# A change to a kernel

A Trainium2 kernel in Tile. Each change is traced through the code before it is run; then its result is given, and at the end why.

## The inputs

From the reference program:

~~~python
D_MODEL = 1024
BATCH = 1
SEQ = 1024
DEPTH = 1
MEM_LEN = 256
RMS_EPS = 1e-6
SB_HEADS = 16
SB_HEAD_DIM = 64
SB_WIDTH = SB_HEADS * SB_HEAD_DIM
SB_BLOCK = 128
SSM_EXPAND = 2
SSM_INNER = SSM_EXPAND * D_MODEL
SSM_HEAD_DIM = 64
SSM_HEADS = SSM_INNER // SSM_HEAD_DIM
SSM_GROUPS = 4
SSM_STATE = 128
SSM_CONV = 4
SSM_CHUNK = 128
SSM_CONV_DIM = SSM_INNER + 2 * SSM_GROUPS * SSM_STATE
XA_HEADS = 4
XA_HEAD_DIM = D_MODEL // XA_HEADS
FFN_HIDDEN = ((8 * D_MODEL + 767) // 768) * 256
IN_SIZES = (SB_WIDTH, SB_WIDTH, SB_WIDTH, SSM_INNER, SSM_CONV_DIM, SSM_HEADS, D_MODEL, D_MODEL)
IN_WIDTH = 3 * SB_WIDTH + SSM_INNER + SSM_CONV_DIM + SSM_HEADS + 2 * D_MODEL
kernel_name = "hybrid_stickbreak_ssd_gated_block"
_drawn_inputs = setup_inputs
def setup_inputs(seed: int = 0) -> dict:
    key = jax.random.key(seed)
    ks = jax.random.split(key, 32)
    f32 = jnp.float32
    def dense(k, shape, fan_in):
        return jax.random.normal(k, shape, f32) * (fan_in ** -0.5)
    def gain(k, shape):
        return 1.0 + 0.02 * jax.random.normal(k, shape, f32)
    dt0 = jnp.exp(jax.random.uniform(ks[5], (DEPTH, SSM_HEADS), f32,
                                     minval=math.log(1e-3), maxval=math.log(1e-1)))
    dt_bias = dt0 + jnp.log(-jnp.expm1(-dt0))
    a_log = jnp.log(jax.random.uniform(ks[6], (DEPTH, SSM_HEADS), f32, minval=1.0, maxval=16.0))
    return {
        "x": jax.random.normal(ks[0], (BATCH, SEQ, D_MODEL), f32),
        "mem": jax.random.normal(ks[1], (BATCH, MEM_LEN, D_MODEL), f32),
        "g_pre_mix": gain(ks[2], (DEPTH, D_MODEL)),
        "w_in": dense(ks[3], (DEPTH, D_MODEL, IN_WIDTH), D_MODEL),
        "conv_w": dense(ks[4], (DEPTH, SSM_CONV, SSM_CONV_DIM), SSM_CONV),
        "conv_b": 0.01 * jax.random.normal(ks[7], (DEPTH, SSM_CONV_DIM), f32),
        "dt_bias": dt_bias,
        "a_log": a_log,
        "d_skip": 1.0 + 0.1 * jax.random.normal(ks[8], (DEPTH, SSM_HEADS), f32),
        "g_ssm_norm": gain(ks[9], (DEPTH, SSM_INNER)),
        "w_br_att": dense(ks[10], (DEPTH, SB_WIDTH, D_MODEL), SB_WIDTH),
        "w_br_ssm": dense(ks[11], (DEPTH, SSM_INNER, D_MODEL), SSM_INNER),
        "w_mix_out": dense(ks[12], (DEPTH, D_MODEL, D_MODEL), D_MODEL),
        "g_post_mix": gain(ks[13], (DEPTH, D_MODEL)),
        "g_pre_xa": gain(ks[14], (DEPTH, D_MODEL)),
        "g_mem": gain(ks[15], (DEPTH, D_MODEL)),
        "w_xq": dense(ks[16], (DEPTH, D_MODEL, D_MODEL), D_MODEL),
        "w_xkv": dense(ks[17], (DEPTH, D_MODEL, 2 * D_MODEL), D_MODEL),
        "w_xo": dense(ks[18], (DEPTH, D_MODEL, D_MODEL), D_MODEL),
        "g_post_xa": gain(ks[19], (DEPTH, D_MODEL)),
        "g_pre_ffn": gain(ks[20], (DEPTH, D_MODEL)),
        "w_gu": dense(ks[21], (DEPTH, D_MODEL, 2 * FFN_HIDDEN), D_MODEL),
        "w_down": dense(ks[22], (DEPTH, FFN_HIDDEN, D_MODEL), FFN_HIDDEN),
        "g_post_ffn": gain(ks[23], (DEPTH, D_MODEL)),
    }
def setup_inputs(seed=0):
    import zlib
    import numpy as np
    out = dict(_drawn_inputs(seed))
    spreads = {}
    factors = {'conv_b': 6.044,
     'g_ssm_norm': 4.316,
     'g_post_mix': 3.446,
     'g_pre_xa': 4.465,
     'g_mem': 3.002,
     'g_post_xa': 12.957,
     'g_pre_ffn': 11.753,
     'g_post_ffn': 23.603}
    for name, (base, spread) in spreads.items():
        noise = np.random.default_rng([zlib.crc32(name.encode()), seed]).standard_normal(out[name].shape)
        drawn = base * np.exp(spread * noise) if base else spread * noise
        out[name] = __import__('jax').numpy.asarray(drawn.astype(out[name].dtype))
    for name, factor in factors.items():
        out[name] = (out[name] * factor).astype(out[name].dtype)
    return out
~~~

## The kernel

This version passes the check below. Parts that the changes do not touch are left out, as marked.

~~~python
from contextlib import ExitStack
import concourse.bass as bass
import concourse.tile as tile
from concourse import mybir
from concourse.masks import make_identity
from concourse._compat import with_exitstack
F32 = mybir.dt.float32
F32R = mybir.dt.float32r
BF16 = mybir.dt.bfloat16
AF = mybir.ActivationFunctionType
ALU = mybir.AluOpType
PSUM = bass.MemoryType.PSUM
DRAM = bass.MemoryType.DRAM
P = 128
S = 1024
D = 1024
KT = D // P
NCH = S // P
HALF = 512
EPS = 1e-6
C_Q, C_K, C_V, C_Z = 0, 1024, 2048, 3072
C_X, C_DT, C_GA = 5120, 8192, 8224
NH, HD = 16, 64
NG, GH = 4, 8
FFN = 2816
NF = FFN // P
ML = 256
FILL_LEFT, FILL_RIGHT = 96, 224
BIG, FAR = 3.0e38, -(2.0 ** 120)
@with_exitstack
def hybrid_block(ctx, tc, a, out, dbg=None):
    nc = tc.nc
    V, A, G, T = nc.vector, nc.scalar, nc.gpsimd, nc.tensor
    def pool(stack, name, bufs=1, space=None, side=None):
        kw = {} if space is None else {"space": space}
        if side is not None:
            kw["side"] = side
        if space is not DRAM:
            kw["reuse_waits"] = "tile"
        return stack.enter_context(tc.tile_pool(name=name, bufs=bufs, **kw))
    uid = [0]
    def mk(pl, shape, dt, tag, bufs=None):
        uid[0] += 1
        kw = {} if bufs is None else {"bufs": bufs}
        return pl.tile(shape, dt, tag=tag, name=f"{tag}_{uid[0]}", **kw)
    dram = pool(ctx, "scratch", 1, DRAM)
    def scr(name, shape, dt=F32):
        return dram.tile(shape, dt, tag=name, name=name)
    x_in, w_in = a["x"][0], a["w_in"][0]
    xs_d = [scr(f"xs_d{g}", [S, HALF]) for g in range(NG)]
    zs_d = scr("zs_d", [S, 2048])
    bf_d = scr("bf_d", [NG, P, S])
# ... lines 53 to 58 stand in the diff
    key_d = scr("key_d", [2, 32, S])
    end_d = scr("end_d", [1, NCH, 32])
    dt_d = scr("dt_d", [32, S])
    hb_d = [scr(f"hb_d{i}", [P, 4, HALF]) for i in range(2)]
    kT_d = scr("kT_d", [P, KT, ML])
    vx_d = scr("vx_d", [ML, D])
    gu_d = scr("gu_d", [FFN, S])
    x2_d = scr("x2_d", [S, D])
    x3_d = scr("x3_d", [S, D])
    u_d = scr("u_d", [4, P, HALF])
    dts_d = scr("dts_d", [2, P, S // 4])
    turn = [0]
    def hi_sb(o, i, eng=None):
        if eng is None:
            turn[0] += 1
            eng = "pa"[turn[0] % 2]
        if eng == "p":
            G.tensor_scalar(o, i, 1.0, 0.0, ALU.mult, ALU.add)
        elif eng == "v":
            V.tensor_copy(o, i)
        else:
            A.activation(o, i, AF.Copy)
    def lo_of(o, i, hi, eng=V):
        eng.tensor_tensor(o, i, hi.bitcast(F32), ALU.subtract)
    def mm3(ps, sh, sl, mh, ml, start, stop):
        first = T.matmul(ps, sh, mh, start=start, stop=False)
        T.matmul(ps, sh, ml, start=False, stop=False)
        T.matmul(ps, sl, mh, start=False, stop=stop)
        return first
    def load_split(wp, src, shape, rb=3, eng=None):
        raw = mk(wp, shape, F32, "wraw", bufs=rb)
        nc.sync.dma_start(raw, src)
        hi = mk(wp, shape, F32R, "whi")
        lo = mk(wp, shape, F32R, "wlo")
        hi_sb(hi, raw, eng)
        lo_of(lo, raw, hi)
        return hi, lo
    def colblock(w, c0, n=P):
        return w[:, c0:c0 + n].rearrange("(k p) f -> p k f", p=P)
    cp = pool(ctx, "const")
    ident = mk(cp, [P, P], F32, "ident")
    make_identity(nc, ident)
    rows = {"conv_b": 0, "g_ssm_norm": 24}
    prmT = mk(cp, [P, 256], F32, "prmT")
    def columns(pp, tag, sp, stag):
        both = mk(sp, [P, 4, P], F32, stag)
        prm = [both[:, i] for i in range(2)]
        G.memset(both[:, 0:2], 0.0)
        nc.sync.dma_start(prm[0][0:96, :], a["conv_w"][0].rearrange("t (f p) -> (t f) p", p=P))
        for nm, n in (("conv_b", 24), ("g_ssm_norm", 16)):
            nc.sync.dma_start(prm[1][rows[nm]:rows[nm] + n, :], a[nm][0].rearrange("(f p) -> f p", p=P))
        for i, t in enumerate(prm):
            ps = mk(pp, [P, 4, P], F32, tag)[:, 0]
            T.transpose(ps, t, ident)
            A.activation(prmT[:, i * P:(i + 1) * P], ps, AF.Copy)
        nc.sync.dma_start(dsk, a["d_skip"][0].partition_broadcast(P))
    def pcol(nm, k):
        c = P + rows[nm] + k
        return prmT[:, c:c + 1]
    def cw(t, f):
        return prmT[:, t * 24 + f:t * 24 + f + 1]
    dsk = mk(cp, [P, 32], F32, "dsk")
    mhalf = mk(cp, [P, 1], F32, "mhalf")
    G.memset(mhalf, -0.5)
    mone = mk(cp, [P, 1], F32, "mone")
    G.memset(mone, -1.0)
    warm = mk(cp, [P, 1], F32, "warm")
    A.activation(warm, mone, AF.Square)
    stats = pool(ctx, "stats", 16)
    def filler(name, bytes_, side=None):
        mk(pool(ctx, name, side=side), [P, bytes_ // 4], F32, name)
    filler("fill_l", FILL_LEFT)
    filler("fill_r", FILL_RIGHT, "right")
    def rstd_of(ms):
        r = mk(stats, [P, 1], F32, "rstd")
        G.tensor_scalar(r, ms, EPS, None, ALU.add)
        G.tensor_tensor(r, r, mhalf, ALU.pow)
        return r
    def pre_norm(psp, xt, yt, gbc, outs):
        ms = mk(stats, [P, 1], F32, "ms")
        A.activation(yt, xt, AF.Square, scale=D ** -0.5, accum_out=ms)
        V.scalar_tensor_tensor(yt, xt, rstd_of(ms), gbc, ALU.mult, ALU.mult)
        for kh, (hi, lo) in enumerate(outs):
# ... lines 142 to 145 left out
            V.tensor_tensor(lo, pt, hi.bitcast(F32), ALU.subtract)
# ... lines 147 to 150 left out
    def winograd_weights(rawp, sfp, swp, loads, pool_ops=0):
# ... lines 152 to 159 left out
        G.tensor_tensor(s2, s1, a11, ALU.subtract)
        G.tensor_tensor(s3, a11, a21, ALU.subtract)
        G.tensor_tensor(s4, a12, s2, ALU.subtract)
# ... lines 163 to 166 left out
        for i, t in enumerate((a11, s1, s2, a12, s3, s4, a22)):
            w = both[i][:, 0], both[i][:, 1]
            on_pool = i < pool_ops
            hi_sb(w[0], t, "p" if on_pool else "a")
            lo_of(w[1], t, w[0], G if on_pool else V)
# ... lines 172 to 181 left out
    def winograd_pair(psp, ws, hb, y):
# ... lines 183 to 197 left out
        acc3(pa_, wa22, hb["t4"], False, True)
        return pa_
    HB = ("b11", "b21", "b22", "t1")
    HT = ("t2", "t3", "t4")
    LATE_GATES = 4
    with ExitStack() as pa:
# ... lines 204 to 214 left out
        def block(rp, r0, c0):
            ts = []
            for j in range(2):
                t = mk(rp, [P, 2, HALF], F32, "zr")
                nc.sync.dma_start(t, w_in[r0 + j * 256:r0 + (j + 1) * 256, c0:c0 + HALF].rearrange("(k p) f -> p k f", p=P))
# ... lines 220 to 223 left out
        def product(ps, ts, nm, first, last):
            bh, bl = hb[nm]
            def step(k):
                def run():
# ... lines 228 to 230 left out
                    hi_sb(wh, raw, "a")
                    lo_of(wl, raw, wh)
# ... lines 233 to 247 left out
        with ExitStack() as p1:
# ... lines 249 to 268 left out
            hi_sb(wdh, wd, "p")
            lo_of(wdl, wd, wdh, G)
# ... lines 271 to 281 left out
            def put(nm, c, t, eng=V):
                hi, lo = (x[:, :, c * P:(c + 1) * P] for x in hb[nm])
                A.activation(hi, t, AF.Copy)
                eng.tensor_tensor(lo, t, hi.bitcast(F32), ALU.subtract)
                return hi, lo
            def dt_raw(c, q):
                du = mk(mt4, [32, P], F32, "du")
                pdt = mk(psp, [P, HALF], F32, "pdt", bufs=1)
# ... lines 290 to 294 left out
            def first_half(c):
                q = []
                for kh, nm in enumerate(("b11", "b21")):
                    q.append(put(nm, c, turned(xts[c], kh)))
                return lambda: dt_raw(c, q)
            def second_half(c):
# ... lines 301 to 303 left out
                t1, t2, t3, t4_ = [mk(tt, [P, 4, P], F32, "tc") for _ in range(4)]
                A.activation(t3, x12, AF.Copy)
                V.tensor_tensor(t1, x12, b11[0], ALU.subtract)
                V.tensor_tensor(t1, t1, b11[1], ALU.subtract)
                q12 = [mk(bt, [P, 4, P], F32R, n) for n in ("b12h", "b12l")]
                hi_sb(q12[0], t3, "a")
                lo_of(q12[1], t3, q12[0], G)
                for i in range(2):
                    nc.sync.dma_start(hb_d[i][:, :, cs], q12[i].bitcast(F32))
                V.tensor_tensor(t3, x22, t3, ALU.subtract)
                V.tensor_tensor(t2, x22, t1, ALU.subtract)
                q22 = put("b22", c, x22)
                put("t1", c, t1, G)
                V.tensor_tensor(t4_, b21[0], t2, ALU.subtract)
# ... lines 318 to 320 left out
                put("t4", c, t4_, G)
                return lambda: dt_raw(c + 4, (q12, q22))
            def v_out(c, i, x, to):
                A.activation(to, x, AF.Copy)
                nc.sync.dma_start(v_d[1 + c * P:1 + (c + 1) * P, i * HALF:(i + 1) * HALF], to)
# ... lines 326 to 337 left out
            def ahead(c0, out_, keep):
                st = {}
                def load():
                    st["w"] = block(rv, 0, c0), block(rv, 512, c0)
                def open_():
                    st["ps"] = [mk(psa, [P, HALF], F32, "ma") for _ in range(4)]
# ... lines 344 to 373 left out
            for i, s in enumerate(steps_v + steps_z):
# ... lines 375 to 386 left out
        with ExitStack() as p1:
# ... lines 388 to 394 left out
            for i in range(2):
                nc.sync.dma_start(v_d[0:1, i * HALF:(i + 1) * HALF], zrow[0:1])
# ... lines 397 to 403 left out
            def put_v(c, i, x):
                vt = mk(op, [P, S], F32, "zo")[:, 0:HALF]
                A.activation(vt, x, AF.Copy)
                nc.sync.dma_start(v_d[1 + c * P:1 + (c + 1) * P, i * HALF:(i + 1) * HALF], vt)
            def dt_chain():
                QT = S // 4
                aneg, dtb = [mk(cp, [P, 1], F32, n) for n in ("aneg", "dtb")]
                rooms = [mk(kp, [P, HALF], F32, "zk") for _ in range(4)]
# ... lines 412 to 447 left out
                for j, t in enumerate((dtf, acs)):
# ... lines 449 to 452 left out
                tied(V.tensor_tensor(key, keep, acs, ALU.subtract))
                for (src, dst), (hi, lo) in zip(((acs, sum_d), (key, key_d)), ((u, e), (rc, q_))):
                    hi, lo = hi.bitcast(F32R), lo.bitcast(F32R)
                    V.tensor_copy(hi, src)
                    lo_of(lo, src, hi)
                    for j, t in enumerate((hi, lo)):
# ... lines 459 to 461 left out
            def token_major(j, c0, put, i0, early=False, beside=()):
                beside = iter(beside)
                bb = ((psa, "ma"), (psb, "mb"))[::1 if j % 2 == 0 else -1]
                def bank(x):
                    pl, tag = bb[x]
                    return [mk(pl, [P, HALF], F32, tag) for _ in range(4)]
# ... lines 468 to 470 left out
                def times(*args):
                    for f in product(*args):
                        f()
                        next(beside, None)
                if not early:
                    b11_, b21_, b22_, b12_ = block(rv, 0, c0), block(rp, 0, c0 + HALF), block(rp, 512, c0 + HALF), block(rv, 512, c0)
                    pa_ = bank(0)
                    times(pa_, b11_, "b11", True, False)
                else:
                    b21_, b22_, b11_, b12_ = block(rp, 0, c0 + HALF), block(rp, 512, c0 + HALF), block(rv, 0, c0), block(rv, 512, c0)
                    u = us[j]
                    if u is None:
                        u = [mk(zu, [P, HALF], F32, "zu") for _ in range(4)]
                        for c in range(4):
                            nc.sync.dma_start(u[c], u_d[c])
                s1 = [mk(rp, [P, 2, HALF], F32, "zr") for _ in range(2)]
# ... lines 487 to 489 left out
                both(lambda q: E_.tensor_tensor(s3[q], b11_[q], b21_[q], ALU.subtract))
                s2 = b11_
                both(lambda q: E_.tensor_tensor(s2[q], s1[q], b11_[q], ALU.subtract))
                if not early:
                    u = copied(pa_)
                pb_ = bank(1)
                times(pb_, s2, "t2", True, True)
                if not early:
                    times(pa_, b12_, "b21", False, True)
                s4 = b12_
                both(lambda q: G.tensor_tensor(s4[q], b12_[q], s2[q], ALU.subtract))
                for c in range(4):
                    V.tensor_tensor(u[c], u[c], pb_[c], ALU.add)
                pb_ = bank(1)
                times(pb_, s1, "t1", True, False)
                if not early:
                    for c in range(4):
                        put(c, i0, pa_[c])
                pa_ = bank(0)
                times(pa_, s3, "t3", True, False)
                w = []
                for c in range(4):
                    w.append(mk(kp, [P, HALF], F32, "zk"))
                    V.tensor_tensor(w[c], u[c], pb_[c], ALU.add)
                times(pb_, s4, "b22", False, True)
                for c in range(4):
                    V.tensor_tensor(w[c], w[c], pa_[c], ALU.add)
                    put(c + 4, i0 + 1, w[c])
                times(pa_, b22_, "t4", False, True)
                for c in range(4):
                    x = mk(kp, [P, HALF], F32, "zk")
                    V.tensor_tensor(x, u[c], pb_[c], ALU.add)
                    put(c + 4, i0, x)
                for c in range(4):
                    V.tensor_tensor(u[c], u[c], pa_[c], ALU.add)
                    put(c, i0 + 1, u[c])
            token_major(0, C_V, put_v, 0, True)
            token_major(1, C_Z, put_z, 0, True, dt_chain())
            token_major(2, C_Z + 2 * HALF, put_z, 2)
        pz.close()
        ph = ExitStack()
        dtp = pool(ph, "dtp", side="right")
        dtm = mk(dtp, [P, NCH, 32], F32, "dtm")
        acm = mk(dtp, [P, NCH, 32], F32, "acm")
        eam = mk(dtp, [P, NCH, 32], F32, "eam")
        wm = mk(dtp, [P, NCH, 32], F32, "wm")
        cdm = mk(dtp, [P, NCH, 32], F32, "cdm")
        with ExitStack() as p1:
            rp = pool(p1, "xraw", 3, side="right")
            sfp = pool(p1, "xsf", 3, side="right"), pool(p1, "xsf4", 1, side="right")
            swp = pool(p1, "xsw", 9)
            t4 = pool(p1, "t4b", 6)
            t2 = pool(p1, "t2c", 2)
            dts = mk(pool(p1, "dts"), [P, 2, S // 4], F32, "dts")
            psp = pool(p1, "psx0", 6, PSUM)
            ps1 = pool(p1, "ps1b", 2, PSUM)
            def adjacent(c0):
                def loads(r, kh):
                    yield r.rearrange("p k b f -> p k (b f)"), w_in[kh * 512:(kh + 1) * 512, c0:c0 + 2 * P].rearrange("(k p) f -> p k f", p=P)
                return loads
            pend = []
            def tail(f, acc):
                dst = xs_d[f // 4][:, (f % 4) * P:(f % 4 + 1) * P] if f < 16 else bt_d[f - 16]
                for half in range(2):
                    pt = mk(ps1, [P, HALF], F32, "tr")
                    for c in range(4):
                        cc = half * 4 + c
                        T.transpose(pt[:, c * P:(c + 1) * P], acc[:, cc * P:(cc + 1) * P], ident)
                    st = mk(t2, [P, HALF], F32, "b2")
                    A.activation(st, pt, AF.Copy)
                    nc.sync.dma_start(dst[half * HALF:(half + 1) * HALF].rearrange("(c p) f -> p c f", p=P),
                                      st.rearrange("p (c f) -> p c f", f=P))
            def conv(f, y):
                acc = mk(t4, [P, S], F32, "b4")
                A.activation(acc, y, AF.Identity, scale=cw(3, f), bias=pcol("conv_b", f))
                for sh in (1, 2, 3):
                    V.scalar_tensor_tensor(acc[:, sh:], y[:, :S - sh], cw(3 - sh, f), acc[:, sh:], ALU.mult, ALU.add)
                A.activation(y, acc, AF.Sigmoid)
                V.tensor_tensor(acc, acc, y, ALU.mult)
                if 16 <= f < 20:
                    nc.sync.dma_start(bf_d[f - 16], acc)
                if f >= 20:
                    nc.sync.dma_start(cf_d[f - 20], acc)
                else:
                    pend.append((f, acc))
# ... lines 575 to 581 stand in the diff
                p = winograd_pair(psp, ws, hb, ys)
                while pend:
                    tail(*pend.pop(0))
# ... lines 585 to 590 stand in the diff
            order = [t[2] for t in sorted(order, key=lambda t: t[:2])]
            order.remove(gts[-1])
            order.append(gts[-1])
            def dt_columns():
                for i, dst in enumerate((dtm, acm)):
                    src = dts[:, i]
                    ps = mk(ps1, [P, HALF], F32, "tr")
                    for j in range(2):
                        T.transpose(ps[:, j * P:(j + 1) * P], src[:, j * P:(j + 1) * P], ident)
                        V.tensor_copy(dst.rearrange("p (q j) h -> p j q h", j=2)[:, j],
                                      ps[:, j * P:(j + 1) * P].rearrange("p (q h) -> p q h", h=32))
                nc.sync.dma_start(end_d, acm[P - 1:P])
                nc.sync.dma_start(cdm, end_d[0].partition_broadcast(P))
                A.activation(eam, acm, AF.Exp)
                V.tensor_tensor(wm, cdm, acm, ALU.subtract)
                A.activation(wm, wm, AF.Exp)
                V.tensor_tensor(wm, wm, dtm, ALU.mult)
# ... lines 608 to 617 stand in the diff
            for i in range(2):
                nc.sync.dma_start(b12[i].bitcast(F32), hb_d[i])
            quarters = [[hb["b11"], b12], [hb["b21"], hb["b22"]]]
            def hT(k, half):
                return tuple(t[:, k % 4, :] for t in quarters[k // 4][half])
        pa2.close()
        with ExitStack() as p2:
            wp = pool(p2, "w2", 2, side="right")
            vp = pool(p2, "vp", 2, side="right")
            t2 = pool(p2, "t2b", 2, side="right")
            cb_ = pool(p2, "cst2", 1, side="right")
            bp = pool(p2, "beta", 4, side="right")
            wt = pool(p2, "wt", 4, side="right")
            qk = pool(p2, "qk", 4, side="right")
            psm = pool(p2, "psm", 2, PSUM)
            psc = pool(p2, "psc", 3, PSUM)
            pst = pool(p2, "pst", 2, PSUM)
            psv = pool(p2, "psv", 1, PSUM)
            mask = mk(cb_, [P, S], BF16, "mask")
            V.memset(mask, 0.0)
            G.affine_select(mask[:, S - P:], mask[:, S - P:], [[-1, P]], ALU.is_gt, 1.0, base=0, channel_multiplier=1)
            marks = []
            PIN = 8
            FQ = 1
            def dense(c0, evac):
                st = {}
                def first():
                    st["w"] = load_split(wp, colblock(w_in, c0), [P, KT, P], 1)
                def part(half, kk):
                    def run():
                        if kk == 0:
                            st["ps"] = mk(psm, [P, HALF], F32, "mm")
                        whi, wlo = st["w"]
                        for k in range(kk * FQ, kk * FQ + FQ):
                            ins = mm3(st["ps"], whi[:, k, :], wlo[:, k, :], *hT(k, half), k == 0, k == KT - 1)
                            if k == kk * FQ and len(marks) >= PIN:
                                issue_behind(ins, marks[-PIN])
                        if kk == KT // FQ - 1:
                            evac(st["ps"], half)
                    return run
                return [first] + [part(half, kk) for half in range(2) for kk in range(KT // FQ)]
            heads = {}
            def qk_proj(hp):
                for j in range(2):
                    heads[2 * hp + j] = {}
                def ev_q(ps, half):
                    sl = slice(half * HALF, (half + 1) * HALF)
                    for j in range(2):
                        hd = heads[2 * hp + j]
                        if half == 0:
                            hd["q"] = mk(qk, [P, S], F32R, "qs")
                        pj = ps[j * HD:(j + 1) * HD]
                        q = hd["q"]
                        A.activation(q[0:HD, sl], pj, AF.Copy)
                        V.tensor_tensor(q[HD:P, sl], pj, q[0:HD, sl].bitcast(F32), ALU.subtract)
                def ev_k(ps, half):
                    sl = slice(half * HALF, (half + 1) * HALF)
                    for j in range(2):
                        hd = heads[2 * hp + j]
                        if half == 0:
                            hd["kh"] = mk(qk, [P, S], F32R, "kh")
                            hd["kl"] = mk(qk, [P, S], F32R, "kl")
                        pj = ps[j * HD:(j + 1) * HD]
                        kh, kl = hd["kh"], hd["kl"]
                        A.activation(kh[0:HD, sl], pj, AF.Copy)
                        V.tensor_tensor(kl[0:HD, sl], pj, kh[0:HD, sl].bitcast(F32), ALU.subtract)
                        nc.sync.dma_start(kh[HD:P, sl].bitcast(F32), kh[0:HD, sl].bitcast(F32))
                        nc.sync.dma_start(kl[HD:P, sl].bitcast(F32), kl[0:HD, sl].bitcast(F32))
                return dense(C_Q + hp * P, ev_q), dense(C_K + hp * P, ev_k)
            def gate_proj(gi):
                def ev(ps, half):
                    gt = mk(t2, [P, HALF], F32, "gt")
# ... lines 690 to 714 stand in the diff
                    ns_.append(nt)
                    for s0 in range(0, L, HALF):
                        s1 = min(L, s0 + HALF)
                        ps = mk(psc, [P, HALF], F32, "sc")[:, :s1 - s0]
                        T.matmul(ps, hd["q"][:, b * P:(b + 1) * P], hd["kh"][:, s0:s1], start=True, stop=False)
                        marks.append(T.matmul(ps, hd["q"][:, b * P:(b + 1) * P], hd["kl"][:, s0:s1], start=False, stop=True))
                        A.activation(nt[:, s0:s1], ps, AF.Sigmoid, scale=-(HD ** -0.5))
                    V.tensor_tensor_scan(nt[:, 0:L][:, ::-1], nt[:, 0:L][:, ::-1], mask[:, S - L:][:, ::-1], 1.0, ALU.mult, ALU.max)
                return run
            ots = {}
            LAG = 3
            def values(h, half, ns_):
                st = {}
                ni = 4 * (half + 1)
                def tr(i):
                    t0 = max(0, i - 4 * half)
                    pt = mk(pst, [P, HALF], F32, "tr")
                    for tb in range(t0, 4):
                        T.transpose(pt[:, tb * P:(tb + 1) * P], ns_[tb][:, i * P:(i + 1) * P], ident)
                    wh = mk(wt, [P, HALF], F32R, "wth")
                    wl = mk(wt, [P, HALF], F32R, "wtl")
                    A.activation(wh[:, t0 * P:], pt[:, t0 * P:], AF.Identity, bias=mone)
                    V.scalar_tensor_tensor(wl[:, t0 * P:], pt[:, t0 * P:], -1.0, wh[:, t0 * P:].bitcast(F32), ALU.add, ALU.subtract)
                    st[i] = (wh, wl, t0 * P)
                def av(i):
                    if i == 0:
                        st["po"] = mk(psv, [P, HALF], F32, "av")
                    po, vt = st["po"], heads[h]["v"]
                    wh, wl, off = st[i]
                    T.matmul(po[:, off:], vt[:, i, :], wh[:, off:], start=i == 0, stop=False)
                    marks.append(T.matmul(po[:, off:], vt[:, i, :], wl[:, off:], start=False, stop=i == ni - 1))
                    if i == ni - 1:
                        hp, j = h // 2, h % 2
                        if (hp, half) not in ots:
                            ots[hp, half] = mk(t2, [P, HALF], F32, "oT")
                        o = ots[hp, half]
                        tmp = mk(t2, [P, HALF], F32, "gt")[0:HD]
                        A.activation(tmp, po[HD:P], AF.Copy)
                        V.tensor_tensor(o[j * HD:(j + 1) * HD], po[0:HD], tmp, ALU.add)
                        if j == 1:
                            nc.sync.dma_start(o_d[hp * P:(hp + 1) * P, half * HALF:(half + 1) * HALF], o)
                def step(i):
                    def run():
                        if i < ni:
                            tr(i)
                        if i >= LAG:
                            av(i - LAG)
                    return run
                return [step(i) for i in range(ni + LAG)]
            def interleave(*lists):
                items = []
                for n, (l, a0, a1) in enumerate(lists):
                    for i, f in enumerate(l):
                        items.append((a0 + (a1 - a0) * (i + 0.5) / len(l), n, f))
                for _, _, f in sorted(items, key=lambda t: t[:2]):
                    f()
            def qk_quanta(hp):
                if hp >= NH // 2:
                    return [[]] * 4
                q, k = qk_proj(hp)
                n = KT // FQ + 1
                return [q[:n], q[n:] + k[:1], k[1:n], k[n:]]
            for q in qk_quanta(0):
                for f in q:
                    f()
            NM = 2 * NH
            ns_ = {m: [] for m in range(NM)}
            nxt = qk_quanta(1)
            interleave(([scores(0, 0, tb, ns_[0]) for tb in range(4)], 0, 0.7), (nxt[0], 0, 1))
            late = [f for gi in range(16 - LATE_GATES, 16) for f in gate_proj(gi)]
            for m in range(NM):
                h, half = m // 2, m % 2
                hp, r = m // 4, m % 4
                s1 = [scores((m + 1) // 2, (m + 1) % 2, tb, ns_[m + 1]) for tb in range(4)] if m + 1 < NM else []
                if r == 3:
                    nxt = qk_quanta(hp + 2)
                dn = nxt[(r + 1) % 4]
                if m >= NM - 5:
                    n = -(-len(late) // (NM - m))
                    dn, late = late[:n], late[n:]
                interleave((values(h, half, ns_[m]), 0, 1), (s1, 0, 0.7), (dn, 0, 1))
    accp = pool(ctx, "a8", 4)
    acc_ = [mk(accp, [P, 2, S], F32, "a8") for _ in range(4)]
    acc = [acc_[f // 2][:, f % 2, :] for f in range(KT)]
    with ExitStack() as p3:
# ... lines 800 to 802 left out
        t4 = pool(p3, "s4p", 3)
# ... lines 804 to 809 left out
        def bc(t, c, g, n=HD):
            return t[:, c, g * GH:(g + 1) * GH].unsqueeze(2).to_broadcast([P, GH, n])
        def v3(t, n=HD):
# ... lines 813 to 828 left out
        G.affine_select(u, u, [[0, 4], [1, P]], ALU.is_gt, 0.0, base=0, channel_multiplier=-1)
# ... lines 830 to 832 left out
        def open_four(g, q):
# ... lines 834 to 838 left out
            bfm = d["bfm"] = mk(sm, [P, HALF], F32, "bfm", bufs=1)
            nc.sync.dma_start(bfm, bf_d[g][:, cols])
            cfm = d["cfm"] = mk(sm, [P, HALF], F32, "cfm", bufs=1)
            nc.sync.dma_start(cfm, cf_d[g][:, cols])
            btm = mk(sm, [P, 4, P], F32, "btm", bufs=1)
# ... lines 844 to 846 left out
            hi_sb(bh, btm, "a")
            lo_of(bl, btm, bh)
            ch = d["ch"] = mk(sm, [P, HALF], F32R, "ch")
            cl = d["cl"] = mk(sm, [P, HALF], F32R, "cl")
            hi_sb(ch, cfm, "a")
            lo_of(cl, cfm, ch)
            pm = mk(ps, [P, 4, P], F32, "dec", bufs=2)
# ... lines 854 to 859 left out
        def prep(n):
            g, c = divmod(n, NCH)
# ... lines 862 to 875 left out
            seg = d["seg"] = mk(t4, [P, GH, P], F32, "s4")
            for j in range(2):
                hs = slice(4 * j, 4 * j + 4)
                pe = mk(ps, [P, 4, P], F32, "dec", bufs=2)
# ... lines 880 to 883 left out
            if c < NCH - 1:
# ... lines 885 to 887 left out
                xwh = d["xwh"] = mk(t2, [P, HALF], F32R, "s2r", bufs=4)
                xwl = d["xwl"] = mk(t2, [P, HALF], F32R, "s2r", bufs=4)
                hi_sb(xwh, xw, "a")
                lo_of(xwl, xw, xwh)
        def states(n):
            g, c = divmod(n, NCH)
            d, gd = chk[n], grp[g]
            if c == NCH - 1:
# ... lines 896 to 907 left out
            hi_sb(sth, state, "a")
            lo_of(stl, state, sth)
            gd["st", c + 1] = (sth, stl)
        def outp(n):
            g, c = divmod(n, NCH)
# ... lines 913 to 918 left out
            G.tensor_tensor(v3(y), v3(xs), dsk[:, g * GH:(g + 1) * GH].unsqueeze(2).to_broadcast([P, GH, HD]), ALU.mult)
# ... lines 920 to 926 left out
            for h in range(GH - 1, -1, -1):
                hs = slice(max(0, h * HD - 32), (h + 1) * HD)
# ... lines 929 to 933 left out
            junk = mk(t2, [P, HALF], BF16, "junk", bufs=1)
# ... lines 935 to 938 left out
        def flip(n):
            g, c = divmod(n, NCH)
# ... lines 941 to 952 left out
            V.tensor_tensor(gd["ol", half][:, :, sl], pt, oh.bitcast(F32), ALU.subtract)
# ... lines 954 to 956 left out
        def branch_load(g, fh, kk):
# ... lines 958 to 963 left out
            for j in range(2):
# ... lines 965 to 967 left out
                V.scalar_tensor_tensor(w[:, k, 1], raw[:, j], gain, w[:, k, 0].bitcast(F32), ALU.mult, ALU.subtract)
        def branch(g, half, f):
# ... lines 970 to 973 left out
            pb = mk(ps, [P, HALF], F32, "mm", bufs=2)
# ... lines 975 to 986 left out
        def memory(m):
# ... lines 988 to 992 left out
            for kh in range(2):
                pt = mk(ps, [P, 4, P], F32, "mm", bufs=2)
# ... lines 995 to 998 left out
                V.tensor_tensor(mlo[:, ks, cs], pt, mh[:, ks, cs].bitcast(F32), ALU.subtract)
        def mem_quanta():
            st = {"n": 0}
            def two_loads(src, k):
# ... lines 1003 to 1009 left out
                hi_sb(hi, raw, "a")
                lo_of(lo, raw, hi)
# ... lines 1012 to 1016 left out
            def kpart(f, q):
                def run():
                    if q == 0:
                        st["p"] = mk(ps, [P, HALF], F32, "mm", bufs=2)
# ... lines 1021 to 1035 left out
            def vpart(n, kk, m):
                def run():
                    if kk == 0:
                        st["pv", m] = mk(ps, [P, HALF], F32, "mm", bufs=2)
# ... lines 1040 to 1055 left out
            for i, ps_ in enumerate(parts):
# ... lines 1057 to 1069 left out
        NN = NG * NCH
        loads = {}
        for g in range(NG):
            for i, (fh, kk) in enumerate(((0, 0), (0, 1), (1, 0), (1, 1))):
                loads.setdefault(g * NCH + AHEAD + 3 + i, []).append((g, fh, kk))
        todo = []
        for n in range(-AHEAD, NN + 4):
# ... lines 1077 to 1081 left out
            if todo and todo[0][0] <= n:
                todo.pop(0)[1]()
# ... lines 1084 to 1089 left out
            if todo and todo[0][0] <= n:
                todo.pop(0)[1]()
            if 0 <= n - 2 < NN:
                flip(n - 2)
                if (n - 2) % 4 == 3:
                    g, c = divmod(n - 2, NCH)
                    fs = list(range(KT)) if c == 3 else list(range(4, KT)) + list(range(4))
                    todo += [(n + 2, lambda g=g, hf_=c // 4, f=f: branch(g, hf_, f)) for f in fs]
        for t in todo:
            t[1]()
    ph.close()
    def big_weight(wb, w, npool=0):
        wh, wl = [], []
        for k in range(KT):
            raw = mk(wb, [P, D], F32, "wraw", bufs=2)
            nc.sync.dma_start(raw, w[k * P:(k + 1) * P, :])
            both = mk(wb, [P, 2, D], F32R, f"bw{k}", bufs=1)
            wh.append(both[:, 0, :])
            wl.append(both[:, 1, :])
            hi_sb(wh[k], raw, "p" if k < npool else None)
            lo_of(wl[k], raw, wh[k], G if k < npool else V)
# ... lines 1111 to 1113 left out
    with ExitStack() as p4:
# ... lines 1115 to 1119 left out
        def branch_weights(f):
            both = mk(wp, [P, 2, KT, P], F32R, f"both{f % 2}")
            raw = mk(wp, [P, KT, P], F32, "wraw", bufs=2)
            nc.sync.dma_start(raw, colblock(a["w_br_att"][0], f * P))
            hi_sb(both[:, 0], raw, None if f else "a")
            lo_of(both[:, 1], raw, both[:, 0])
# ... lines 1126 to 1128 left out
        for k in range(KT):
            oh.append(mk(op, [P, S], F32R, f"oh{k}"))
            ol.append(mk(op, [P, S], F32R, f"ol{k}"))
            for half in range(2):
# ... lines 1133 to 1135 left out
                hi_sb(oh[k][:, sl], t, "a")
                lo_of(ol[k][:, sl], t, oh[k][:, sl])
# ... lines 1138 to 1156 left out
    def out_proj(half, act, w, t4, psp, x_src, x_dst, gpost, gpre, nxt):
        wh, wl = w
        for ci in range(4):
            c = half * 4 + ci
            cs = slice(ci * P, (ci + 1) * P)
            xt = mk(t4, [P, D], F32, "x4")
# ... lines 1163 to 1169 left out
            yt = mk(t4, [P, D], F32, "x4")
# ... lines 1171 to 1182 left out
    t4 = pool(xt4, "t4x", 3)
    psx = ExitStack()
    psp = pool(psx, "psx", 2, PSUM)
    def quad(pl, tag):
        return [tuple(mk(pl, [P, 4, HALF], F32R, tag) for _ in range(2)) for _ in range(2)]
    def wq_load(rawp, tag, src, rb=None, eng=None):
# ... lines 1189 to 1192 left out
        hi_sb(hi, raw, eng)
        lo_of(lo, raw, hi)
# ... lines 1195 to 1206 left out
    with ExitStack() as q1:
# ... lines 1208 to 1210 left out
        for half in range(2):
            sl = slice(half * HALF, (half + 1) * HALF)
            mg.append(quad(h2, "h2"))
            for k in range(KT):
                hi, lo = mg[half][k // 4]
                hi_sb(hi[:, k % 4, :], acc[k][:, sl], "a")
                lo_of(lo[:, k % 4, :], acc[k][:, sl], hi[:, k % 4, :])
        hx = [quad(accp, "a8")]
        out_proj(0, mg[0], wmix, t4, psp, x_in, x2_d, gpost, gpre, hx[0])
        hx.append(quad(h2, "h2"))
        out_proj(1, mg[1], wmix, t4, psp, x_in, x2_d, gpost, gpre, hx[1])
# ... lines 1222 to 1225 left out
    with ExitStack() as q2:
# ... lines 1227 to 1240 left out
        for f in range(KT):
            held[f] = wqs[f] if f < 2 else wq_load(t4, "x4", colblock(a["w_xq"][0], f * P))
# ... lines 1243 to 1248 left out
        def soft(half, h):
            pt = prob[half, h] = mk(prp, [P, 4, ML], F32, "prob")
            mx = mk(stats, [P, 4], F32, "mx", bufs=4)
            sm_ = mk(stats, [P, 4], F32, "sm", bufs=4)
# ... lines 1253 to 1264 left out
        def turn_(half, h):
            for mt in range(2):
# ... lines 1267 to 1271 left out
                V.tensor_tensor(lo, pt, hi.bitcast(F32), ALU.subtract)
                pT[half, h, mt] = hi, lo
        def mix(half, h, out):
            for d in range(2):
# ... lines 1276 to 1281 left out
                V.tensor_tensor(lo[:, kk % 4, :], po, hi[:, kk % 4, :].bitcast(F32), ALU.subtract)
# ... lines 1283 to 1287 left out
        for m in range(2):
            t = mk(t4, [P, D], F32, "x4")
# ... lines 1290 to 1292 left out
            hi_sb(vh[m], t, "a")
            lo_of(vl[m], t, vh[m])
        steps = [(half, h) for half in range(2) for h in range(4)]
        turn_(0, 0)
        for i, (half, h) in enumerate(steps):
# ... lines 1298 to 1302 left out
    with ExitStack() as q3:
# ... lines 1304 to 1308 left out
        out_proj(0, ox[0], wxo, t4, psp, x2_d, x3_d, gpost, gpre, hf[0])
        hf.append(quad(h2, "h2"))
        out_proj(1, ox[1], wxo, t4, psp, x2_d, x3_d, gpost, gpre, hf[1])
        with behind(marks[NCH + AFTER_O]):
            wgu = [wq_load(wbig, "wraw", colblock(a["w_gu"][0], c0), 2, "a") for c0 in (0, FFN)]
# ... lines 1314 to 1320 left out
    with ExitStack() as q4:
# ... lines 1322 to 1327 left out
        def gated(f, half, gate, up):
            sg = mk(t2, [P, HALF], F32, "t2")
            A.activation(sg, gate, AF.Sigmoid)
            V.tensor_tensor(sg, sg, gate, ALU.mult)
            V.tensor_tensor(sg, sg, up, ALU.mult)
            nc.sync.dma_start(gu_d[f * P:(f + 1) * P, half * HALF:(half + 1) * HALF], sg)
        def standard(f):
            ws = wgu if f == 0 else [wq_load(rp, "wr", colblock(w_gu, c0 + f * P)) for c0 in (0, FFN)]
            for half in range(2):
                gate, up = pre if f == half == 0 else [proj(w, hf[half]) for w in ws]
                gated(f, half, gate, up)
        b11, b21 = hf[0]
        b12, b22 = hf[1]
        t1, t2_, t3 = [tuple(mk(pl, [P, 4, HALF], F32R, tag) for _ in range(2))
                       for pl, tag in ((h2, "h2"), (h2, "h2"), (tx, "tx"))]
        def whole(pair, k, eng):
            t = mk(t2, [P, HALF], F32, "t2")
            eng.tensor_tensor(t, pair[0][:, k, :].bitcast(F32), pair[1][:, k, :].bitcast(F32), ALU.add)
            return t
        def split(t, pair, k):
            hi_sb(pair[0][:, k, :], t, "a")
            lo_of(pair[1][:, k, :], t, pair[0][:, k, :])
        def combos(k):
            x11, x12, x22 = [whole(b, k, V) for b in (b11, b12, b22)]
            V.tensor_tensor(x11, x12, x11, ALU.subtract)
            split(x11, t1, k)
            V.tensor_tensor(x12, x22, x12, ALU.subtract)
            split(x12, t3, k)
            V.tensor_tensor(x22, x22, x11, ALU.subtract)
            split(x22, t2_, k)
# ... lines 1358 to 1362 left out
        t4n = tuple(mk(h2, [P, 4, HALF], F32R, "h2") for _ in range(2))
        for k in range(4):
            x21, x = whole(b21, k, V), whole(t2_, k, V)
            V.tensor_tensor(x21, x21, x, ALU.subtract)
            split(x21, t4n, k)
        hw = dict(b11=b11, b21=b21, b22=b22, t1=t1, t2=t2_, t3=t3, t4=t4n)
# ... lines 1369 to 1376 left out
        def split_rows(raw, i, j):
# ... lines 1378 to 1382 left out
            hi_sb(hi, raw, "a")
            lo_of(lo, raw, hi)
# ... lines 1385 to 1388 left out
        for i in range(2):
            o0.append([])
            for j, src in enumerate((gu_d, w_dn)):
# ... lines 1392 to 1395 left out
    with q6, ExitStack() as q5:
# ... lines 1397 to 1403 left out
        yac_ = [mk(accp, [P, 2, D], F32, "a8") for _ in range(4)]
        yac = [yac_[c // 2][:, c % 2, :] for c in range(NCH)]
        bank = [0]
        def banks():
            bank[0] ^= 1
            return [mk(psp, [P, HALF], F32, "dn" + "ab"[bank[0]]) for _ in range(4)]
        def rows(t, f, n=1):
            return t[f * P:(f + n) * P, :].rearrange("(j p) s -> p j s", p=P)
        def plain(ps, ops, c, n, start, stop):
            cs, ns = slice(c * P, (c + 1) * P), slice(n * HALF, (n + 1) * HALF)
            for i, ((gh, gl), (dh, dl)) in enumerate(ops):
# ... lines 1415 to 1418 left out
        for c in range(NCH):
# ... lines 1420 to 1426 left out
        def group(fs, first, last=False):
# ... lines 1428 to 1442 left out
            for i, (g, d) in enumerate(raws):
# ... lines 1444 to 1448 left out
            def operands(i, nm):
# ... lines 1450 to 1453 left out
                elif nm == "5":
                    t = q["5"] = tmp()
                    G.tensor_tensor(t[:, 0], q["a21"], q["a22"], ALU.add)
                    E_.tensor_tensor(t[:, 1], q["b12"], q["b11"], ALU.subtract)
                    src = t
                elif nm == "6":
                    t = q["6"] = tmp()
                    G.tensor_tensor(t[:, 0], q["5"][:, 0], q["a11"], ALU.subtract)
                    E_.tensor_tensor(t[:, 1], q["b22"], q["5"][:, 1], ALU.subtract)
                    src = t
                elif nm == "3":
                    t = q["3"] = tmp()
                    G.tensor_tensor(t[:, 0], q["a12"], q["6"][:, 0], ALU.subtract)
                    G.tensor_tensor(t[:, 1], q["b21"], q["6"][:, 1], ALU.subtract)
                    src = t[:, 0], q["b22"]
                elif nm == "7":
                    t = tmp()
                    G.tensor_tensor(t[:, 0], q["a11"], q["a21"], ALU.subtract)
                    G.tensor_tensor(t[:, 1], q["b22"], q["b12"], ALU.subtract)
# ... lines 1473 to 1477 left out
                if isinstance(src, tuple):
                    for j in range(2):
                        hi_sb(o[:, 0, j], src[j], "a")
                        lo_of(o[:, 1, j], src[j], o[:, 0, j])
                else:
                    hi_sb(o[:, 0], src, "a")
                    lo_of(o[:, 1], src, o[:, 0])
                return o
            def product(ps, nm, start, stop, into, after=None, ops=None):
                if ops is None:
# ... lines 1488 to 1492 left out
                for c, i in ci:
                    o, cs = ops[i], slice(c * P, (c + 1) * P)
                    st, sp = start and i == 0, stop and i == n - 1 and after is None
# ... lines 1496 to 1498 left out
                    if i == n - 1:
                        if after is not None:
# ... lines 1501 to 1505 left out
                        if after is not None:
# ... lines 1507 to 1540 left out
        def banks_of(b):
            return [mk(psp, [P, HALF], F32, "dn" + "ab"[b]) for _ in range(4)]
# ... lines 1543 to 1575 left out
        def end_load():
# ... lines 1577 to 1579 left out
            for i in range(2):
                ends.append(tuple(split_rows(r[:, i], i, j) for j, r in enumerate(r2)))
# ... lines 1582 to 1585 left out
    if dbg is not None:
# ... lines 1587 to 1610 left out
~~~

## The check

Each version is built for the chip and then run in the instruction-level simulator with its race detector on. The run must end, and the outputs must be finite and agree with the reference within bounds. A version can fail by a data race, a semaphore race, a deadlock, NaN or inf, wrong values, a read of memory that it has not written, or a refusal by the build. The simulator fills memory that was never written with NaN and refuses most reads of bytes that still belong to an earlier tile. Tile gives a tile its slot at its first write; tiles of one tag take their slots in the order in which the code first writes them, while other ready work may be reordered; a deadlock over slots is found when the kernel is built. The race detector takes semaphore waits and drains, with what follows from them, as order. Queue order serves between TensorE's matmuls and transposes, except in the row-tile case below; on another engine it does not order a compute instruction's write after an earlier compute instruction's read, whatever the distance. It also counts as data races, when nothing orders them, two engines on one PSUM bank and 32-partition quadrant, reads included; two matmuls from different row tiles of one tiling mode into one bank and quadrant; and two Pool instructions in which different Q7 cores both read or both write the same 16 partitions, the cores being counted from each operand's start partition. A wait on an engine's compute instruction covers its earlier compute instructions. Most reads of SBUF or PSUM bytes last written under another tensor's name are refused, padding included.

## Change 1, to the kernel above

~~~diff
--- before.py
+++ after.py
@@ -53,6 +53,7 @@
     cf_d = scr("cf_d", [NG, P, S])
     bt_d = [scr(f"bt_d{g}", [S, P]) for g in range(NG)]
     v_d = scr("v_d", [S + 1, D])
+    dv_d = scr("dv_d", [S, NH * P])
     g_d = scr("g_d", [2 * D, S])
     o_d = scr("o_d", [D, S])
     sum_d = scr("sum_d", [2, 32, S])
@@ -575,7 +576,22 @@
             def gate(f, y):
                 A.activation(y, y, AF.Sigmoid)
                 nc.sync.dma_start(g_d[f * P:(f + 1) * P, :], y)
-            def pair(c0, f, fin, npool):
+            def differences(hp):
+                va, vb = [mk(t4, [P, S], F32, "b4") for _ in range(2)]
+                for t, r in ((va, 0), (vb, 1)):
+                    nc.sync.dma_start(t.rearrange("p (c d) -> p c d", d=P),
+                                      v_d[r:S + r, hp * P:(hp + 1) * P].rearrange("(c p) d -> p c d", p=P))
+                def split():
+                    V.tensor_tensor(va, va, vb, ALU.subtract)
+                    dv = va.rearrange("p (c d) -> p c d", d=P)
+                    for j, t in enumerate((vb, va)):
+                        vt = t.bitcast(F32R).rearrange("p (c d) -> p c d", d=P)
+                        hi_sb(vt[:, :, 0:HD], dv[:, :, j * HD:(j + 1) * HD], "a")
+                        lo_of(vt[:, :, HD:P], dv[:, :, j * HD:(j + 1) * HD], vt[:, :, 0:HD])
+                        h = 2 * hp + j
+                        nc.sync.dma_start(dv_d[:, h * P:(h + 1) * P].rearrange("(c p) d -> p c d", p=P), vt.bitcast(F32))
+                return split
+            def pair(c0, f, fin, npool, beside=()):
                 ws = winograd_weights(rp, sfp, swp, adjacent(c0), npool)
                 y = [mk(t4, [P, S], F32, "b4") for _ in range(2)]
                 ys = [[t[:, 0:HALF], t[:, HALF:S]] for t in y]
@@ -585,6 +601,8 @@
                 A.activation(ys[1][0], p, AF.Copy)
                 fin(f, y[0])
                 fin(f + 1, y[1])
+                for h in beside:
+                    differences(h)()
             jobs = [(C_X + f * P, f, conv) for f in list(range(16, 24, 2)) + list(range(0, 16, 2))]
             gts = [(C_GA + f * P, f, gate) for f in range(0, 16 - LATE_GATES, 2)]
             order = [(-(-(i + 0.5) / len(l)), n, j) for n, l in enumerate((jobs, gts)) for i, j in enumerate(l)]
@@ -608,10 +626,13 @@
                 A.activation(cdm, cdm, AF.Exp)
             for j in range(2):
                 nc.sync.dma_start(dts[:, j], dts_d[j])
+            todo = NH // 2
             for i, j in enumerate(order):
                 if i == 8:
                     dt_columns()
-                pair(*j, 3 if i == 0 else 0)
+                n = 0 if j[2] is not gate else 2 if todo > 6 else 1
+                pair(*j, 3 if i == 0 else 0, range(NH // 2 - todo, NH // 2 - todo + n))
+                todo -= n
             while pend:
                 tail(*pend.pop(0))
             b12 = tuple(mk(hp_, [P, 4, HALF], F32R, "t1" + s) for s in "hl")
@@ -690,25 +711,14 @@
                     A.activation(gt, ps, AF.Sigmoid)
                     nc.sync.dma_start(g_d[gi * P:(gi + 1) * P, half * HALF:(half + 1) * HALF], gt)
                 return dense(C_GA + gi * P, ev)
-            dvs = {}
-            def differences(h):
-                j = h % 2
-                if j == 0:
-                    va, vb = [mk(vp, [P, NCH, P], F32, n, bufs=1) for n in ("va", "vb")]
-                    for t, r in ((va, 0), (vb, 1)):
-                        nc.sync.dma_start(t, v_d[r:S + r, h * HD:(h + 2) * HD].rearrange("(c p) d -> p c d", p=P))
-                    G.tensor_tensor(va, va, vb, ALU.subtract)
-                    dvs[0] = va
-                dv = dvs[0][:, :, j * HD:(j + 1) * HD]
-                vt = mk(vp, [P, NCH, P], F32R, "v")
-                hi_sb(vt[:, :, 0:HD], dv, "p")
-                lo_of(vt[:, :, HD:P], dv, vt[:, :, 0:HD], G)
-                heads[h]["v"] = vt
+            def values_of(h):
+                vt = heads[h]["v"] = mk(vp, [P, NCH, P], F32R, "v")
+                nc.sync.dma_start(vt.bitcast(F32), dv_d[:, h * P:(h + 1) * P].rearrange("(c p) d -> p c d", p=P))
             def scores(h, half, tb, ns_):
                 def run():
                     hd = heads[h]
                     if half == 0 and tb == 0:
-                        differences(h)
+                        values_of(h)
                     b = half * 4 + tb
                     L = (b + 1) * P
                     nt = mk(bp, [P, (half + 1) * HALF], F32, f"n{half}")
~~~

### Trace

1. The hunks in order.
- Hunk 1 adds the DRAM scratch `dv_d`, shape [1024, 2048] fp32.
- Hunk 2 adds `differences(hp)` in the projection phase: two tiles `va`, `vb` of tag "b4" (pool `t4b`, 6 bufs, [128, 1024] fp32), two loads from `v_d`, a subtract on V, hi on A, lo on V, two stores to `dv_d`. `pair` gains `beside`.
- Hunk 3 calls `differences(h)()` at the end of `pair`.
- Hunk 4 adds the counter `todo` that hands head pairs to the gate jobs.
- Hunk 5 removes the old `differences(h)` (tags "va", "vb", G ops) and adds `values_of(h)`, which loads tile "v" from `dv_d`. No PSUM bank and no hand-written semaphore is touched.

2. Does the counter cover all 8 head pairs? `gts` has f = 0, 2, ..., 10, since `16 - LATE_GATES` = 12: six gate jobs. `todo` starts at 8.
- Gate 1: 8 > 6, n = 2, range(0, 2), todo 6.
- Gate 2: 6 > 6 is false, n = 1, range(2, 3), todo 5.
- Gates 3, 4, 5: hp = 3, 4, 5, todo ends at 2.
- Gate 6: n = 1, range(6, 7), todo 1.
- Conv jobs have n = 0 and an empty range.
The total is 2 + 5 = 7. `differences` runs for hp = 0..6 and never for hp = 7. `order.remove(gts[-1])` followed by `order.append` moves the last gate and adds none. After the loop no further `pair` or `differences` call follows. Columns h * 128 of `dv_d` for h = 14, 15, which are 1792..2047, have no writer.

3. Who reads those columns? `scores` calls `values_of(h)` when `half == 0 and tb == 0`. In the main loop `scores((m + 1) // 2, (m + 1) % 2, ...)` reaches h = 14 at m = 27 and h = 15 at m = 29. The load `dv_d[:, 1792:1920]` then reads scratch that no instruction wrote. The two outcomes to weigh are a refused read or a NaN fill. The NaN would go through `T.matmul(po[:, off:], vt[:, i, :], ...)` into `o_d` rows 896..1023 and on to the output. This fault is certain on every schedule, in phase p2.

4. The loads in `differences`. `v_d[r:S + r, hp * P:(hp + 1) * P]` covers rows 0..1023 and 1..1024 of a 1025-row tensor. The old columns `h * HD:(h + 2) * HD` with h = 2hp are hp * 128..hp * 128 + 128, the same. Row 0 is written from `zrow`, and rows 1..1024 by `put_v` and `v_out`, in the two earlier `p1` blocks, before these reads in program order. The SBUF view "p (c d) -> p c d" keeps the partition in dim 0. In bounds and written.

5. The split for j = 0. `t = vb`. After `V.tensor_tensor(va, va, vb, subtract)` the tile `vb` is dead. `hi_sb` writes `vb[:, c, 0:64]` from `dv[:, c, 0:64]`. `lo_of` writes `vb[:, c, 64:128]` = `dv[:, c, 0:64]` minus hi. Source and destination are different tiles, so head 2hp is stored correctly, and `va` is unchanged.

6. The split for j = 1. `t = va`, in place. Could the hi write destroy data still needed? `hi_sb` writes `va[:, c, 0:64]` from `va[:, c, 64:128]`. The columns 0:64 were read by the j = 0 hi on A and the j = 0 lo on V. Both come earlier in program order on the same tile, and Tile tracks this write-after-read and places the wait. Within the activation, input and output elements are disjoint. `lo_of` then writes `va[:, c, 64:128]` = `va[:, c, 64:128]` minus `va[:, c, 0:64]`, with output exactly equal to the first input, element for element. The result is lo of head 2hp + 1. Values are right.

7. Operand legality. `va` and `vb` are allocated F32 and written through `bitcast(F32R)`. Both dtypes have 4 bytes. All operands start at partition 0, so the two SBUF inputs of the V ops share a quadrant. The stores use `vt.bitcast(F32)` to an F32 tensor, and the load uses `vt.bitcast(F32)` from it, so no DMA casts. The Trainium skill, page "DMA: Bandwidth & Descriptors", allows a cast only on GpSimd and says a float32r destination always casts. The bitcast to F32 avoids that on `nc.sync`. Each run is 512 bytes, 1024 runs per DMA over 16 engines, 64 each, far below the descriptor limit. Whether a matmul may take an F32R tile filled by DMA: the Trainium skill does not say. The printed instruction has matching 4-byte dtypes on both sides and breaks no stated rule.

8. Slots of "b4", 6 bufs: can the new tiles deadlock? Sort keys are (i + 0.5)/12 for conv jobs and (i + 0.5)/6 for gates. The order begins J0 (0.042), G0 (0.083), J1 (0.125), J2 (0.208), G1 (0.25).
- J0 has f = 16: y0, y1, acc0, acc1 take 4 slots. The y tiles free after `V.tensor_tensor(acc, acc, y, mult)`. The accs wait in `pend`.
- G0: y0, y1 make 4 live with the two accs. `while pend: tail(...)` frees the accs, and it needs only PSUM "tr" and "b2".
- `differences(0)`: va, vb make 4 at most with the ys. `differences(1)` makes 6 at most.
- J1's y tiles wait on G0's `g_d` stores or on the `dv_d` stores, none of which needs a further "b4" slot.
Every release depends only on instructions earlier in program order than the allocation that waits. For the last gate, `pend` is emptied inside the pair before `differences(6)`. No cycle, and no growth of the pool.

9. Neighbours on the engines. On A, Copy activations follow the gate's Sigmoid on other tiles. On V, the subtract waits for both loads. The `nc.sync` queue gains loads that wait for a slot and stores that wait for V. Those waits refer to earlier work only.

10. The removed block. It took with it the G subtract, hi and lo, and the tags "va" and "vb" from `vp`, which shrinks by 8 KiB per partition. The tile "v" keeps 2 bufs. Its writer is now one DMA covering all [128, 8, 128], and `av` reads `vt[:, i, :]` after it through the tile dependency. The slot for head h + 2 is released by the last `av` of head h at m = 2h + 1. The load for h + 2 is issued at m = 2h + 3, which is later. The store-to-load order on `dv_d` is tracked through the DRAM tile for h = 0..13.

11. Weighing. Steps 4 to 10 close without a race, deadlock or illegal operand. The single fault is that of steps 2 and 3: `2 if todo > 6 else 1` over six gates yields seven pairs, so heads 14 and 15 load `dv_d` columns 1792..2047 that nothing wrote. The event met first is the DMA read itself. The simulator's stated behaviour for never-written memory is a NaN fill, with refusal stated for bytes of an earlier tile or another name. `dv_d` is a fresh scratch tensor in a pool that lives for the whole kernel, so its bytes had no earlier owner, and the load should carry NaN into `vt`, `po`, `o_d` and the output. The forecast is failure by NaN, with a refused unwritten read as the second candidate.

Verdict before the run: it produces NaN or inf (chance of passing: 3 in 100).

### Result

The version produced NaN or inf.

~~~text
NonfiniteError: dv_d_69 has 131072 nan elements, 100%
~~~

## Trying a fix

Steps 2 and 3 found this fault. The 131072 NaN elements of `dv_d_69` are 1024 rows by 128 columns, one whole `values_of` load, hence 100%; by those steps the first is h = 14. The six gates must hand out eight pairs, not seven.

~~~diff
--- before.py
+++ after.py
@@ -631,5 +631,5 @@
                 if i == 8:
                     dt_columns()
-                n = 0 if j[2] is not gate else 2 if todo > 6 else 1
+                n = 0 if j[2] is not gate else 2 if todo > 4 else 1
                 pair(*j, 3 if i == 0 else 0, range(NH // 2 - todo, NH // 2 - todo + n))
                 todo -= n
~~~

With `todo > 4` the six gates take 2, 2, 1, 1, 1 and 1 pairs, so hp = 0..7 are each written once and `todo` ends at 0. The second gate now holds two pairs, at most six "b4" tiles as in the first, with `pend` emptied before. The space is unchanged. What remains is a race that the NaN stop hid, or a slot fault of the second gate's added pair, which the build would find; step 8 argues against the latter. Chance of passing: 88 in 100.

The patched version passed the check.

The pass confirms that eight pairs over six gates give every head a writer in `dv_d`, and it shows no second fault behind the NaN stop; the patched version was not run on a chip. The patch cures the fault in one line. It adds no wait of its own and gives up no part of the change. No other counter in the printed lines needs mending.

## Why change 1 failed

The deciding rule is the check's: memory that was never written is filled with NaN. Before the change, `scores` called `differences(h)` for each head itself, so no count could fall short.

A chip would be harmed too (not run): heads 14 and 15 would multiply whatever bytes the scratch holds into `o_d` rows 896..1023.

The trace in hindsight. The deciding steps were step 2, which counted seven pairs over six gates, and step 3, which found the reader. One forecast went further than the run did: step 11, with "carry NaN into `vt`, `po`, `o_d` and the output", and step 3 along the same path, while the run stopped at the scratch tensor. The result settles NaN against a refused read. The patched version clears the slot, in-place split and DMA-filled F32R doubts of steps 6 to 8 in the check only. Steps 4 and 8 rested partly on left-out lines (`zrow`, `winograd_pair`).

To carry over. When work moves from on-demand calls into a producer loop driven by a counter, run the counter by hand over the real number of trips. Compare the set of indices written to the scratch with the set that the consumer loads.
